# A change to a kernel

A Trainium2 kernel in Tile. Each change is traced through the code before it is run; then its result is given, and at the end why.

## The reference

~~~python
import jax, jax.numpy as jnp
from jax import lax
import numpy as np
D_MODEL = 1024
BATCH = 1
SEQ = 1024
DEPTH = 1
CHUNK = 64
Q_BLOCK = 128
HEAD_DIM = 64
FOX_HEADS = 8
SB_HEADS = 8
FOX_WIDTH = FOX_HEADS * HEAD_DIM
SB_WIDTH = SB_HEADS * HEAD_DIM
MIX_WIDTH = FOX_WIDTH + SB_WIDTH
IN_SPLITS = (FOX_WIDTH, FOX_WIDTH, FOX_WIDTH, FOX_WIDTH, FOX_HEADS,
             SB_WIDTH, SB_WIDTH, SB_WIDTH, SB_WIDTH)
IN_WIDTH = 4 * FOX_WIDTH + FOX_HEADS + 4 * SB_WIDTH
DEEPNORM_ALPHA = (2.0 * DEPTH) ** 0.25
DEEPNORM_BETA = (8.0 * DEPTH) ** -0.25
LN_EPS = 1e-5
kernel_name = "hybrid_fox_stickbreaking_deepnorm_adaln"
def _layer_norm(x, gain=None, bias=None):
    xf = x.astype(jnp.float32)
    mu = jnp.mean(xf, axis=-1, keepdims=True)
    var = jnp.mean(jnp.square(xf - mu), axis=-1, keepdims=True)
    y = (xf - mu) * lax.rsqrt(var + LN_EPS)
    if gain is not None:
        y = y * gain.astype(jnp.float32) + bias.astype(jnp.float32)
    return y
def _split_columns(h):
    outs, off = [], 0
    for w in IN_SPLITS:
        outs.append(h[..., off:off + w])
        off += w
    return outs
def _to_heads(t, n_heads):
    b, s, _ = t.shape
    return t.reshape(b, s, n_heads, HEAD_DIM).transpose(0, 2, 1, 3)
def _from_heads(t):
    b, h, s, d = t.shape
    return t.transpose(0, 2, 1, 3).reshape(b, s, h * d)
def _fox_block(q, k, v, f_q, f_k, q_pos, k_pos):
    scale = HEAD_DIM ** -0.5
    s = jnp.einsum('bhqd,bhkd->bhqk', q, k).astype(jnp.float32) * scale
    s = s + (f_q[..., :, None] - f_k[..., None, :])
    causal = k_pos[None, :] <= q_pos[:, None]
    s = jnp.where(causal, s, -jnp.inf)
    p = jax.nn.softmax(s, axis=-1)
    return jnp.einsum('bhqk,bhkd->bhqd', p.astype(v.dtype), v)
def _stick_breaking_block(q, k, v, q_pos, k_pos):
    scale = HEAD_DIM ** -0.5
    z = jnp.einsum('bhqd,bhkd->bhqk', q, k).astype(jnp.float32) * scale
    strict = k_pos[None, :] < q_pos[:, None]
    log_beta = jax.nn.log_sigmoid(z)
    log_keep = jnp.where(strict, jax.nn.log_sigmoid(-z), 0.0)
    later = lax.cumsum(log_keep, axis=3, reverse=True) - log_keep
    w = jnp.where(strict, jnp.exp(log_beta + later), 0.0)
    return jnp.einsum('bhqk,bhkd->bhqd', w.astype(v.dtype), v)
def setup_inputs(seed: int = 0) -> dict:
    key = jax.random.key(seed)
    ks = jax.random.split(key, 16)
    x = jax.random.normal(ks[0], (BATCH, SEQ, D_MODEL), jnp.float32)
    c = jax.random.normal(ks[1], (BATCH, D_MODEL), jnp.float32)
    w_ada = jax.random.normal(ks[2], (DEPTH, D_MODEL, 3 * D_MODEL), jnp.float32) * (0.5 * D_MODEL ** -0.5)
    b_ada = 0.02 * jax.random.normal(ks[3], (DEPTH, 3 * D_MODEL), jnp.float32)
    col_scale = []
    for idx, w in enumerate(IN_SPLITS):
        is_value = idx in (2, 6)
        col_scale.append(jnp.full((w,), DEEPNORM_BETA if is_value else 1.0, jnp.float32))
    col_scale = jnp.concatenate(col_scale)
    w_in = jax.random.normal(ks[4], (DEPTH, D_MODEL, IN_WIDTH), jnp.float32) * (D_MODEL ** -0.5) * col_scale
    b_f = 2.0 + 0.5 * jax.random.normal(ks[5], (DEPTH, FOX_HEADS), jnp.float32)
    w_out = jax.random.normal(ks[6], (DEPTH, MIX_WIDTH, D_MODEL), jnp.float32) * (MIX_WIDTH ** -0.5) * DEEPNORM_BETA
    ln_g = 1.0 + 0.02 * jax.random.normal(ks[7], (DEPTH, D_MODEL), jnp.float32)
    ln_b = 0.02 * jax.random.normal(ks[8], (DEPTH, D_MODEL), jnp.float32)
    return {"x": x, "c": c, "w_ada": w_ada, "b_ada": b_ada, "w_in": w_in, "b_f": b_f,
            "w_out": w_out, "ln_g": ln_g, "ln_b": ln_b}
def reference(x, c, w_ada, b_ada, w_in, b_f, w_out, ln_g, ln_b):
    dtype = x.dtype
    seq = x.shape[1]
    n_blocks = seq // Q_BLOCK
    pos = jnp.arange(seq, dtype=jnp.int32)
    for layer in range(DEPTH):
        mod = jax.nn.silu(c) @ w_ada[layer] + b_ada[layer]
        shift = mod[:, :D_MODEL]
        scale = mod[:, D_MODEL:2 * D_MODEL]
        gate = mod[:, 2 * D_MODEL:]
        u = (_layer_norm(x) * (1.0 + scale[:, None, :].astype(jnp.float32))
             + shift[:, None, :].astype(jnp.float32)).astype(dtype)
        h = u @ w_in[layer]
        fq, fk, fv, fg, ff, sq, sk, sv, sg = _split_columns(h)
        log_f = jax.nn.log_sigmoid(ff.astype(jnp.float32) + b_f[layer].astype(jnp.float32))
        f_cum = jnp.cumsum(log_f, axis=1).transpose(0, 2, 1)
        fq, fk, fv = _to_heads(fq, FOX_HEADS), _to_heads(fk, FOX_HEADS), _to_heads(fv, FOX_HEADS)
        sq, sk, sv = _to_heads(sq, SB_HEADS), _to_heads(sk, SB_HEADS), _to_heads(sv, SB_HEADS)
        fox_out, sb_out = [], []
        for i in range(n_blocks):
            qs, ke = i * Q_BLOCK, (i + 1) * Q_BLOCK
            q_pos, k_pos = pos[qs:ke], pos[:ke]
            fox_out.append(_fox_block(fq[:, :, qs:ke], fk[:, :, :ke], fv[:, :, :ke],
                                      f_cum[:, :, qs:ke], f_cum[:, :, :ke], q_pos, k_pos))
            sb_out.append(_stick_breaking_block(sq[:, :, qs:ke], sk[:, :, :ke], sv[:, :, :ke],
                                                q_pos, k_pos))
        y_fox = _from_heads(jnp.concatenate(fox_out, axis=2)) * jax.nn.silu(fg)
        y_sb = _from_heads(jnp.concatenate(sb_out, axis=2)) * jax.nn.silu(sg)
        y = jnp.concatenate([y_fox, y_sb], axis=-1) @ w_out[layer]
        resid = DEEPNORM_ALPHA * x.astype(jnp.float32) + gate[:, None, :].astype(jnp.float32) * y.astype(jnp.float32)
        x = _layer_norm(resid, ln_g[layer], ln_b[layer]).astype(dtype)
    return x
_drawn_inputs = setup_inputs
def setup_inputs(seed=0):
    import zlib
    import numpy as np
    out = dict(_drawn_inputs(seed))
    spreads = {}
    factors = {'b_ada': 8.0, 'b_f': 64.0, 'ln_g': 8.19, 'ln_b': 8.56}
    for name, (base, spread) in spreads.items():
        noise = np.random.default_rng([zlib.crc32(name.encode()), seed]).standard_normal(out[name].shape)
        drawn = base * np.exp(spread * noise) if base else spread * noise
        out[name] = __import__('jax').numpy.asarray(drawn.astype(out[name].dtype))
    for name, factor in factors.items():
        out[name] = (out[name] * factor).astype(out[name].dtype)
    return out
~~~

## The kernel

This version passes the check below. Parts that the changes do not touch are left out, as marked.

~~~python
from contextlib import ExitStack
import concourse.bass as bass
import concourse.tile as tile
from concourse import mybir
from concourse.masks import make_identity
from concourse._compat import with_exitstack
F32 = mybir.dt.float32
F32R = mybir.dt.float32r
AF = mybir.ActivationFunctionType
ALU = mybir.AluOpType
P = 128
SEQ = 1024
D = 1024
NB = 8
NPAIR = 8
# ... lines 16 to 22 left out
def tile_hybrid_layer(
# ... lines 24 to 35 left out
    w_out: bass.AP,
# ... lines 37 to 39 left out
):
    nc = tc.nc
    cp = ctx.enter_context(tc.tile_pool(name="const", bufs=1))
    sb = ctx.enter_context(tc.tile_pool(name="sb", bufs=1))
    ps = ctx.enter_context(tc.tile_pool(name="ps", bufs=1, space=bass.MemoryType.PSUM))
    dr = ctx.enter_context(tc.tile_pool(name="dr", bufs=1, space=bass.MemoryType.DRAM))
    def big(tag, bufs, name, dt=F32, shape=None):
        return sb.tile(shape or [P, 1024], dt, tag=tag, bufs=bufs, name=name)
    def att_tile(name, dt=F32):
        return big("att", 6, name, dt)
    def pt_tile(which, name, dt=F32R, shape=None):
        return big("pth" if which == 0 else "ptl", 3, name, dt, shape)
    def acc_tile(name):
        return ps.tile([P, 512], F32, tag="acc", bufs=2, name=name)
    def pv_tile(name, other=False):
        return ps.tile([P, 512], F32, tag="fl" if other else "pv", bufs=1, name=name)
    def t_tile(name):
        return ps.tile([P, 512], F32, tag="T", bufs=2, name=name)
    def s_tile(name):
        return ps.tile([P, 2, 512], F32, tag="S", bufs=1, name=name)
    RING = 5
# ... lines 61 to 68 stand in the diff
        stack = ExitStack()
        for i in instructions:
            stack.enter_context(tc.issue_after(i.ins))
        return stack
    ident = cp.tile([P, P], F32, tag="ident", name="ident")
    make_identity(nc, ident)
    causal = cp.tile([P, P], F32, tag="causal", name="causal")
    nc.gpsimd.memset(causal, 0.0)
    nc.gpsimd.affine_select(out=causal, in_=causal, pattern=[[-1, P]], base=0,
                            channel_multiplier=1, compare_op=ALU.is_ge, fill=MASKED)
    ones = cp.tile([P, 1], F32, tag="ones", name="ones")
    nc.gpsimd.memset(ones, 1.0)
    half = cp.tile([P, 1], F32R, tag="half", name="half")
    nc.gpsimd.memset(half.bitcast(F32), 0.5)
    qz = [[cp.tile([P, P], F32R, tag=f"qz{h}{b}", name=f"qz{h}{b}") for b in range(2)] for h in range(2)]
# ... lines 84 to 98 stand in the diff
    def ring_w(key):
        return [sb.tile([P, 528], F32R, tag=tag, bufs=RING, name=f"{tag}_{key}") for tag in ("whi", "wlo")]
    def fetch_w(key, src, n, scale=None, home=None):
        raw = raw_tile(f"raw_{key}")[:, :n]
        nc.sync.dma_start(raw, src)
        if scale is not None:
            nc.gpsimd.tensor_tensor(raw, raw, scale, op=ALU.mult)
        hi, lo = home or ring_w(key)
        nc.gpsimd.tensor_scalar(hi[:, :n], raw, 1.0, 1.0, op0=ALU.mult, op1=ALU.mult)
        nc.gpsimd.tensor_tensor(lo[:, :n], raw, hi.bitcast(F32)[:, :n], op=ALU.subtract)
        return hi, lo
    def fetch_half(p, m, h):
        return fetch_w(f"{p}_{m}_{h}", w_qkg[p, m, h], 512)
# ... lines 112 to 116 left out
    c_sb = cp.tile([P, NB], F32, tag="c_sb", name="c_sb")
    nc.scalar.dma_start(c_sb, c_t)
    xt, wss_sb = [], []
    def load_x(t):
        xi = att_tile(f"x_{t}") if t < 6 else pt_tile(0, f"x_{t}", F32)
        nc.sync.dma_start(xi, x[t * P:(t + 1) * P, :])
        xt.append(xi)
    def load_ss(kb):
        t = sb.tile([P, 2, D], F32, tag="v", bufs=3, name=f"wss_{kb}")
        for a in ((0, 1), (1, 2)):
            nc.sync.dma_start(t[:, a[0]:a[1], :], w_ss[kb, :, a[0]:a[1], :])
        wss_sb.append(t)
    bss_sb = cp.tile([P, NB, 2], F32, tag="bss", name="bss_sb")
    sc = cp.tile([P, NB], F32, tag="sc", name="sc")
    nc.scalar.activation(sc, c_sb, AF.Sigmoid)
    nc.gpsimd.tensor_tensor(sc, sc, c_sb, op=ALU.mult)
# ... lines 133 to 137 left out
    def ln_finish(st, name, with_eps=False):
        mv = sb.tile([P, 2], F32, tag="mv", bufs=3, name=f"mv_{name}")
        joined["last"] = nc.vector.bn_aggr(mv, st)
        rs = sb.tile([P, 2], F32, tag="rs", bufs=3, name=f"rs_{name}")
# ... lines 142 to 161 left out
    def norm_x(t, a=0, b=D):
        mv, rs = norm[t]
        xs = xt[t][:, a:b]
        if t in NORM_ON:
            return NORM_ON[t].tensor_scalar(xs, xs, mv[:, 0:1], rs[:, 0:1], op0=ALU.subtract, op1=ALU.mult)
        return nc.scalar.activation(xs, xs, AF.Identity, scale=rs[:, 0:1], bias=rs[:, 1:2])
    def mod_term(kb, i):
        w = wss_sb[kb][:, i, :].rearrange("p (a b) -> p a b", a=2)
        return nc.vector.tensor_tensor_reduce(out=w, in0=sc_all, in1=w, op0=ALU.mult, op1=ALU.add, scale=1.0,
                                              scalar=bss_sb[:, kb, i:i + 1], accum_out=modc[:, kb, i:i + 1])
    xT = {}
    def u_turn(kb, a=0, b=512, tp=None, tiles=None):
        tp = xT[kb, a] = tp or t_tile(f"xT_{kb}_{a}")
        for t in tiles or range(a // P, b // P):
            nc.tensor.transpose(tp[:, t * P - a:t * P - a + P], xt[t][:, kb * P:(kb + 1) * P], ident)
    def u_high(kb, a=0, b=512):
        return nc.scalar.activation(u_hi[kb][:, a:b], xT[kb, a][:, :b - a], AF.Identity,
                                    scale=modc[:, kb, 0:1], bias=modc[:, kb, 1:2])
    def u_full(kb, a=0, b=512):
        full = xT[kb, a][:, :b - a]
        return nc.scalar.activation(full, full, AF.Identity, scale=modc[:, kb, 0:1], bias=modc[:, kb, 1:2])
# ... lines 183 to 185 left out
    def u_rest(kb, a=0, b=512):
        return nc.vector.tensor_tensor(u_lo[kb][:, a:b], xT.pop((kb, a))[:, :b - a],
                                       u_hi[kb].bitcast(F32)[:, a:b], op=ALU.subtract)
    def evac_q(p, ch, acc, qst, heads):
        s = slice(ch * 512, ch * 512 + 512)
        for h in heads:
            r = slice(h * HD, h * HD + HD)
            o = slice((1 - h) * HD, (1 - h) * HD + HD)
            nc.scalar.activation(qst[h][r, s], acc[r, :], AF.Copy, scale=SCALE)
            nc.vector.scalar_tensor_tensor(qst[h][o, s], acc[r, :], SCALE, qst[h].bitcast(F32)[r, s],
                                           op0=ALU.mult, op1=ALU.subtract)
    def evac_k(p, ch, acc, kst, klo, heads):
        s = slice(ch * 512, ch * 512 + 512)
        for h in heads:
            r = slice(h * HD, h * HD + HD)
            o = slice((1 - h) * HD, (1 - h) * HD + HD)
            first = nc.scalar.copy(kst[h][r, s], acc[r, :])
            kf = kst[h].bitcast(F32)
            nc.sync.dma_start(kf[o, s], kf[r, s])
            if p not in CASTS_FIRST:
                last = nc.vector.tensor_tensor(klo[r, s], acc[r, :], kf[r, s], op=ALU.subtract)
        if p in CASTS_FIRST:
            for h in heads:
                r = slice(h * HD, h * HD + HD)
                last = nc.vector.tensor_tensor(klo[r, s], acc[r, :], kst[h].bitcast(F32)[r, s], op=ALU.subtract)
# ... lines 211 to 218 stand in the diff
        s = slice(ch * 512, ch * 512 + 512)
        nc.tensor.matmul(acc, hi[:, c], u_hi[kt][:, s], start=(kt == 0), stop=False)
        nc.tensor.matmul(acc, hi[:, c], u_lo[kt][:, s], start=False, stop=False)
        nc.tensor.matmul(acc, lo[:, c], u_hi[kt][:, s], start=False, stop=(kt == NB - 1))
    qst, kst, klo, sgt, vt = {}, {}, {}, {}, {}
    def make_q(p):
        qst[p] = [big("q", 4, f"q_{p}_{h}", F32R) for h in range(2)]
    def make_k(p):
        kst[p] = [big("k", 4, f"k_{p}_{h}", F32R) for h in range(2)]
        klo[p] = big("kl", 2, f"kl_{p}", F32R)
    def make_g(p):
        sgt[p] = big("sg", 2, f"sg_{p}")
    def evac_m(p, m, ch, acc, heads=(0, 1)):
        if m == 0:
            evac_q(p, ch, acc, qst[p], heads)
        elif m == 1:
            return evac_k(p, ch, acc, kst[p], klo[p], heads)
        else:
            evac_g(p, ch, acc, sgt[p])
    def gen_m(p, m):
        tiles = fetch_m(p, m)
        yield
        (make_q, make_k, make_g)[m](p)
        for ch in ((1, 0) if m == 2 and p >= 4 else (0, 1)):
            acc = acc_tile(f"m_{p}_{m}_{ch}")
            for kt in range(NB):
                m_step(acc, tiles, kt, ch)
                if kt == NB - 1:
                    evac_m(p, m, ch, acc)
                if kt % 2 == 1:
                    yield
    fsb = cp.tile([P, 8, NB], F32, tag="fsb", name="fsb")
    flf = cp.tile([P, 1 + 8 * NB], F32, tag="flf", name="flf")
    nc.gpsimd.memset(flf[:, 0:1], 0.0)
    later = cp.tile([P, 8, NB], F32, tag="later", name="later")
    nc.gpsimd.memset(later, 1.0)
    nc.gpsimd.memset(later[:, :, 0:1], 0.0)
    def make_v(g):
        for p in (2 * g, 2 * g + 1):
            vt[p] = sb.tile([P, NB, 256], F32R, tag="v", bufs=3, name=f"v_{p}")
    v_last = []
    def v_tile(g, t, acc, quarters):
        n = 264 if g == 1 else 256
        ts_ = slice(t * P, (t + 1) * P)
        for kt in range(NB):
            hi, lo = quarters[kt // 2]
            s = slice((kt % 2) * n, (kt % 2) * n + n)
            nc.tensor.matmul(acc[:, :n], u_hi[kt][:, ts_], hi[:, s], start=(kt == 0), stop=False)
            nc.tensor.matmul(acc[:, :n], u_lo[kt][:, ts_], hi[:, s], start=False, stop=False)
# ... lines 268 to 279 left out
    def gen_v(g, quarters=None, tiles=range(NB)):
        n = 264 if g == 1 else 256
        if quarters is None:
            quarters = []
            for h in range(4):
                src = w_vf[h] if g == 1 else w_v[g - (g > 1), h]
# ... lines 286 to 389 left out
    def att_transpose(u):
# ... lines 391 to 393 left out
        for g in range((i // 4) + 1):
# ... lines 395 to 398 left out
            hi, lo = st_pt[p, h, j, g]
# ... lines 400 to 403 left out
            t3 = tp[:, :n * P].rearrange("p (a b) -> p a b", a=n)
# ... lines 405 to 408 left out
        acc = pv_tile(f"pv_{p}_{h}_{j}")
# ... lines 410 to 432 left out
    def chain(gens):
        for g in gens:
            yield from g
    def beside(main, side):
        for x_ in main:
            next(side, None)
            yield
        for _ in side:
            pass
    START = ((0, 0), (0, 1), (0, 2), (1, 0), (1, 1))
    NW = 4
    xt_early = t_tile("xT_early")
    acc0 = [t_tile("st_q0"), acc_tile("st_k0"), acc_tile("st_g0"), pv_tile("st_q1"), pv_tile("st_k1", True)]
    raw_w, split, split_at, used = {}, {}, {}, [0]
# ... lines 447 to 453 left out
    def load_w4(kb, n=1):
        raw = start_raw(n).rearrange("p (m c) -> p m c", m=NW)
        src = w_qkg.rearrange("p m h k c -> (p m) h k c")[0:NW, kb // 4, :, kb % 4 * P:(kb % 4 + n) * P]
# ... lines 457 to 459 left out
    def load_w1(h):
        raw = start_raw(1)
        nc.sync.dma_start(raw, w_qkg[START[NW][0], START[NW][1], h])
        raw_w["h", h] = raw.rearrange("p (m c) -> p m c", m=4)
    def start_split(key):
        n = len(split)
        if n < RING:
            hi, lo = ring_w(f"st{n}")
        else:
            home = (pt_tile(1, f"hw_{n}") if n < RING + 3 else pt_tile(0, f"hw_{n}") if n == RING + 3
                    else big("sg", 2, f"hw_{n}", F32R))
            hi, lo = home[:, :512], home[:, 512:]
        split[key] = hi, lo
# ... lines 473 to 477 left out
    def start_steps(ns, accs, kb, a=0, b=512, parts=(0, 1)):
        s = slice(a, b)
        w = {}
        for n in ns:
            hi, lo = split[("k", kb) if n < NW else ("h", kb // 4)]
            at = n if n < NW else kb % 4
# ... lines 484 to 488 left out
        if 1 in parts:
            for n in ns:
                nc.tensor.matmul(accs[n], w[n][0], u_lo[kb][:, s], start=False, stop=(kb == NB - 1))
    def busy(n):
        for _ in range(n):
# ... lines 494 to 528 left out
    with after(rounded):
        norm_x(3, FIRST, D)
    start_split(("k", 1))
    load_ss(4)
    load_w4(4, 2)
    for p in range(2):
        make_q(p)
        make_k(p)
# ... lines 537 to 544 stand in the diff
            v0_home.update({m: (home[:, 2 * m], home[:, 2 * m + 1]) for m in range(2)})
        v0_raw[n] = start_raw(1)
        nc.sync.dma_start(v0_raw[n], w_v[0, n])
    def v0_split(n):
        hi, lo = v0_w[n] = v0_home[n]
        nc.scalar.copy(hi, v0_raw[n])
        nc.gpsimd.tensor_tensor(lo, v0_raw[n], hi.bitcast(F32), op=ALU.subtract)
    for kb in range(NB):
# ... lines 553 to 559 left out
        start_steps(ALL[:4], acc0, kb, parts=(0,))
        u_turn(kb + 1, tp=xt_early if kb else acc0[NW])
        with after(split_at["k", kb + 1][0]):
            high = u_high(kb + 1)
        if kb == 0:
            with after(high):
                start_split(("h", 0))
            high = split_at["h", 0][0]
        with after(high):
# ... lines 569 to 575 left out
        if kb == 0:
            start_steps(ALL[:4], acc0, kb, parts=(1,))
        else:
            if kb == 1:
                start_steps(ALL[4:], acc0, 0)
            start_steps(ALL[4:], acc0, kb, parts=(0,))
            start_steps(ALL, acc0, kb, parts=(1,))
# ... lines 583 to 614 left out
    def gate_term(kt, h):
        s = slice(h * 512, h * 512 + 512)
        if kt == 0:
            nc.gpsimd.tensor_scalar(gate[:, s], wg[kt][:, s], sc[:, 0:1], 1.0, op0=ALU.mult, op1=ALU.mult)
        else:
            nc.gpsimd.tensor_scalar(wg[kt][:, s], wg[kt][:, s], sc[:, kt:kt + 1], 1.0, op0=ALU.mult, op1=ALU.mult)
            nc.gpsimd.tensor_tensor(gate[:, s], gate[:, s], wg[kt][:, s], op=ALU.add)
    def gen_gate():
        parts = [pt_tile(0, f"gate_{x}") for x in range(2)]
        nc.scalar.copy(parts[0], gate)
        nc.gpsimd.tensor_tensor(parts[1], gate, parts[0].bitcast(F32), op=ALU.subtract)
        for _ in range(GATE):
            yield
        for h in range(2):
            s = slice(h * 512, h * 512 + 512)
            gp = t_tile(f"gate_{h}")
            for part in range(2):
                nc.tensor.matmul(gp, half.to_broadcast([P, P]), parts[part][:, s], start=(part == 0), stop=(part == 1))
            nc.vector.scalar_tensor_tensor(gate[:, s], bg[:, s], 0.5, gp, op0=ALU.mult, op1=ALU.add)
            yield
# ... lines 635 to 639 left out
    def v_first(t, acc):
        for _ in v_tile(0, t, acc, v0_w):
            pass
    v_first(0, late_acc[:, 0, :])
    with after(*v_last):
        for t in (5, 6, 7):
            norm_x(t)
    v_first(1, t_tile("v_0_1"))
    v_first(2, late_acc[:, 1, :])
# ... lines 649 to 654 stand in the diff
        if kb + 2 < NB:
            rounded = late_round(kb + 2)
        start_steps(range(2), acc1, kb, 512, 1024)
        if kb < 4:
            load_gate(kb)
            gate_term(kb, 0)
            gate_term(kb, 1)
        if kb == 3:
# ... lines 663 to 668 left out
            nc.sync.dma_start(bg, b_gate.to_broadcast([P, D]))
# ... lines 670 to 674 left out
    for n in range(5):
# ... lines 676 to 679 left out
        if n == 2:
            floor.append(ps.tile([P, 512], F32, tag="fl", bufs=1, name="floor"))
            nc.vector.memset(floor[0][:, :512 - P], 0.0)
            nc.scalar.copy(floor[0][:, 512 - P:], ident)
    bf_sb = cp.tile([P, 8], F32, tag="bf", name="bf_sb")
# ... lines 685 to 688 left out
    def gen_forget():
        logs = forget_logs()
        for _ in range(FROW):
            yield
        yield from forget_rows(logs)
    wop = {}
    def load_op(name, jp, tags):
        o = OPS.index(name)
        pair = []
        for x_ in range(2):
            tag = tags[x_]
            t = big(tag, {"q": 4, "k": 4, "pth": 3, "ptl": 3}.get(tag, 1), f"w{name}_{jp}_{x_}", F32R)
            nc.sync.dma_start(t.bitcast(F32), wo_dr[o, x_, jp])
            pair.append(t)
        wop[name, jp] = pair
    def w_of(name, j, a=0, b=512):
        at = j % 2 * 512
        return (t[:, at + a:at + b] for t in wop[name, j // 2])
    LOW, HIGH = slice(0, 512), slice(512, 1024)
    def take(key, src):
# ... lines 709 to 799 stand in the diff
        nc.sync.dma_start(lgb[0][0], ln_g.to_broadcast([P, D]))
        nc.sync.dma_start(lgb[0][1], ln_b.to_broadcast([P, D]))
    ps_ln = []
    def ln_to_psum():
        both = s_tile("ps_gain")
        ps_ln.append([both[:, c, :] for c in range(2)])
        ps_ln.append([t_tile(f"ps_bias_{c}") for c in range(2)])
        for i in range(2):
# ... lines 808 to 855 stand in the diff
        acc = acc[:, :b - a]
        nc.tensor.matmul(acc, yh, hi, start=j == 0, stop=False)
        nc.tensor.matmul(acc, yl, hi, start=False, stop=False)
        nc.tensor.matmul(acc, yh, lo, start=False, stop=j == 3)
    lower, upper, c1, u2 = {}, {}, {}, []
    def load_rows(t):
        lower[t] = big("k" if t < 2 else "q", 4, f"r_{4 + t}")
        nc.sync.dma_start(lower[t], x[(4 + t) * P:(5 + t) * P, :])
# ... lines 864 to 871 stand in the diff
            stats[t] = sb.tile([P, 3, 6], F32, tag="st", bufs=3, name=f"st_b{t}")[:, :n, :]
        nc.vector.bn_stats(stats[t][:, h, :], r[:, s])
    def lower_done(t):
        r, row = lower[t], 4 + t
        def small(name):
            return sb.tile([P, 2], F32, tag="rs", bufs=3, name=f"{name}_{row}")
        sums, rs, squares = small("sums"), small("rs"), [pv_tile(f"sq_{x_}_{row}", x_) for x_ in range(2)]
        mv = sb.tile([P, 2], F32, tag="mv", bufs=3, name=f"mv_{row}")
        nc.scalar.activation(r, r, AF.Identity, accum_out=sums[:, 0:1])
        nc.gpsimd.tensor_scalar(mv[:, 0:1], sums[:, 0:1], -1.0 / D, 1.0, op0=ALU.mult, op1=ALU.mult)
        for x_, s in enumerate((LOW, HIGH)):
            nc.scalar.activation(squares[x_], r[:, s], AF.Square, bias=mv[:, 0:1],
                                 accum_out=(sums[:, 1:2], mv[:, 1:2])[x_])
        nc.gpsimd.tensor_tensor(rs[:, 0:1], sums[:, 1:2], mv[:, 1:2], op=ALU.add)
        nc.gpsimd.tensor_scalar(rs[:, 0:1], rs[:, 0:1], 1.0 / D, EPS, op0=ALU.mult, op1=ALU.add)
        nc.gpsimd.tensor_tensor(rs[:, 0:1], rs[:, 0:1], mhalf, op=ALU.pow)
        nc.gpsimd.tensor_tensor(rs[:, 1:2], mv[:, 0:1], rs[:, 0:1], op=ALU.mult)
        nc.scalar.activation(r, r, AF.Identity, scale=rs[:, 0:1], bias=rs[:, 1:2])
    def lower_out(t):
        r, row = lower[t], 4 + t
        for s in (LOW, HIGH):
            nc.gpsimd.tensor_tensor(r[:, s], r[:, s], lgb[0][0][:, s], op=ALU.mult)
            nc.vector.tensor_tensor(r[:, s], r[:, s], lgb[0][1][:, s], op=ALU.add)
        nc.sync.dma_start(out[row * P:(row + 1) * P, :], r)
    def upper_start(t):
        for s, part in ((LOW, c1[t // 2][:, t % 2 * 512:][:, :512]), (HIGH, u2[t // 2][:, t % 2])):
            nc.vector.scalar_tensor_tensor(upper[t][:, s], upper[t][:, s], ALPHA, part,
                                           op0=ALU.mult, op1=ALU.add)
    def upper_done(t):
        r = upper[t]
        final = t == 0
        mv, rs = ln_finish(stats[t], f"b{t}", with_eps=final)
        for a, b in ((0, 512), (512, 832)) if final else ((0, 512), (512, 1024)):
            gain, bias = (ps_ln[i][a // 512][:, :b - a] for i in range(2))
            nc.vector.scalar_tensor_tensor(r[:, a:b], r[:, a:b], mv[:, 0:1], gain,
                                           op0=ALU.subtract, op1=ALU.mult)
            nc.vector.scalar_tensor_tensor(r[:, a:b], r[:, a:b], rs[:, 0:1], bias,
                                           op0=ALU.mult, op1=ALU.add)
            nc.sync.dma_start(out[t * P:(t + 1) * P, a:b], r[:, a:b])
        if final:
            e = slice(832, 1024)
            nc.gpsimd.tensor_scalar(rs[:, 1:2], mv[:, 0:1], rs[:, 0:1], -1.0, op0=ALU.mult, op1=ALU.mult)
            nc.scalar.activation(r[:, e], r[:, e], AF.Identity, scale=rs[:, 0:1], bias=rs[:, 1:2])
            nc.gpsimd.tensor_tensor(r[:, e], r[:, e], lgb[0][0][:, e], op=ALU.mult)
            nc.vector.tensor_tensor(r[:, e], r[:, e], ps_ln[1][1][:, 832 - 512:], op=ALU.add)
            nc.sync.dma_start(out[t * P:(t + 1) * P, e], r[:, e])
    def gen_first_half():
        for p0 in (0, 2):
            ts = (p0, p0 + 1)
            accs = {t: acc_tile(f"p1_{t}") for t in ts}
            for jp in range(2):
                for t in ts:
                    for j in (2 * jp, 2 * jp + 1):
                        block_step(accs[t], "A11", "B11", t, j)
                        yield
# ... lines 927 to 933 stand in the diff
                    y_big("A22", jp)
            for t in ts:
                acc = acc_tile(f"p7_{t}")
                for j in range(4):
                    block_step(acc, "S3", "T3", t, j)
# ... lines 939 to 945 stand in the diff
    def product(acc, yname, wname, t):
        for j in range(4):
            block_step(acc, yname, wname, t, j)
            yield
    def gen_second_half():
        u2[:] = [pt_tile(x_, f"u2_{x_}", F32, [P, 2, 512]) for x_ in range(2)]
        for p0 in (0, 2):
            ts = (p0, p0 + 1)
            for t in ts:
                acc = acc_tile(f"p6_{t}")
                yield from product(acc, "S2", "T2", t)
                nc.vector.tensor_tensor(u2[t // 2][:, t % 2], c1[t // 2][:, t % 2 * 512:][:, :512], acc, op=ALU.add)
                for s in (LOW, HIGH):
                    add_to(lower[t], s, u2[t // 2][:, t % 2])
            if p0 == 2:
                for jp in range(2):
                    load_op("B22", jp, (("u6", "v6"), ("u7", "v7"))[jp])
                for j in range(3):
                    y_ring("S4", j)
# ... lines 965 to 976 stand in the diff
                    upper_start(3 - t)
                    lower_out(t - 2)
        ln_to_psum()
    def gen_last():
        for t in range(3, -1, -1):
            final = t == 0
# ... lines 983 to 985 left out
            for j in range(4):
                block_step(acc, "A12", "B21", t, j)
                yield
            add_to(upper[t], LOW, acc)
            groups = ((0, 256), (256, 512)) if final else ((0, 512),)
            row_stats(upper[t], t, 0, LOW, 1 + len(groups))
            if final:
                nc.gpsimd.tensor_scalar_add(stats[t][:, 0, 2:3], stats[t][:, 0, 2:3], EPS * D)
            for g, (a, b) in enumerate(groups):
                acc = acc_tile(f"p3_{t}_{a}")
                for j in range(4):
# ... lines 997 to 1003 stand in the diff
        tiles = fetch_m(p, 2)
        yield
        make_g(p)
        accs = [acc_tile(f"m_{p}_2_{ch}") for ch in range(2)]
        for kt in range(NB):
            for ch in (1, 0):
                m_step(accs[ch], tiles, kt, ch)
            if kt == NB - 1:
                for ch in (1, 0):
                    evac_m(p, 2, ch, accs[ch])
            name, jp = (("B11", 0), ("B11", 1), ("T3", 0), ("T3", 1), ("S3", 0), ("S3", 1), ("T2", 0), ("T2", 1))[kt]
            (y_two if name == "S3" else load_op)(name, jp, (f"u{kt}", f"v{kt}"))
            yield
    fillers = chain([
        beside(chain([gen_v(0, v0_w, range(4, NB)), gen_m(1, 2)]), gen_gate()),
        gen_m(2, 0), gen_m(2, 1), gen_v(1),
        beside(chain([gen_m(2, 2), gen_m(3, 0), gen_m(3, 1), gen_m(3, 2)]), gen_forget()),
        beside(chain([gen_m(4, 0), gen_m(4, 1), gen_v(2),
# ... lines 1022 to 1028 stand in the diff
    LEAD = 2
    LAG = 2
    W0 = 100.0
# ... lines 1032 to 1045 stand in the diff
        if p < NPAIR - 1:
            return [(p, h, i) for h in range(2) for i in reversed(range(NB))]
        return [(p, h, i + d) for i in reversed(range(0, NB, 2)) for h in range(2) for d in (1, 0)]
    units = [u for p in range(NPAIR) for u in order(p)]
    want = [0.0]
    for p in range(NPAIR):
        size = [W0 + u[2] + 1 for u in order(p)]
        if p == NPAIR - 1:
            size = [1] * G7 + [0] * (16 - G7)
        for w in size:
            for _ in range(2):
                want.append(want[-1] + FILL[p] * w / (2 * sum(size)))
# ... lines 1058 to 1064 stand in the diff
            if k == 16 * 4 - 1:
                load_fb(0)
                load_fb(1)
            if k == 0:
                att_query(units[0])
            with after(*last_evac if k == 0 else ()):
                att_scores(units[k], units[k + 1] if k + 1 < len(units) else None)
            if k == 16 * 4 - 1:
                ps_causal.append(ps.tile([P, 512], F32, tag="fl", bufs=1, name="ps_causal"))
                nc.scalar.copy(ps_causal[0][:, :P], causal)
# ... lines 1075 to 1077 left out
            if 4 <= p < NPAIR - 1 and i == 0:
                load_fb(2 * (p - 4) + h + 2)
        fill(want[2 * k + LEAD + 1])
        while ready:
            att_pv(*ready.pop(0))
        if LAG <= k < len(units) + LAG:
            u = units[k - LAG]
            att_transpose(u)
            seen.add(u)
            if (u[0], u[1], u[2] ^ 1) in seen:
                ready.append((u[0], u[1], u[2] // 2))
        fill(want[2 * k + LEAD + 2])
        if k >= LAST + OUT0:
            for _ in range(TAIL[min(k - LAST - OUT0, len(TAIL) - 1)]):
# ... lines 1092 to 1109 stand in the diff
_OUTS = [((1024, 1024), 'float32')]
def _layout(i):
    import numpy as np
    w_ada, b_ada, w_in, w_out = (np.asarray(i[k])[0] for k in ('w_ada', 'b_ada', 'w_in', 'w_out'))
    a = {}
    a['x'] = np.asarray(i['x'])[0]
# ... lines 1116 to 1134 left out
    a['w_out'] = np.concatenate([w_out[512:], w_out[:512]], 0)
# ... lines 1136 to 1138 left out
def kernel(**inputs):
# ... lines 1140 to 1142 left out
    from concourse import mybir as _mybir
    from concourse.bass_utils import run_bass_kernel_spmd as _run
    nc = _bacc.Bacc("TRN2", target_bir_lowering=False, num_devices=1, dynamic_dma_scratch_size=2048)
    arrays, args = {}, []
    for name, v in _layout(inputs).items():
        a = _np.ascontiguousarray(v)
        arrays[f"in_{name}_dram"] = a
        args.append(nc.dram_tensor(f"in_{name}_dram", a.shape, _mybir.dt.from_np(a.dtype), kind="ExternalInput").ap())
    for i, (shape, dtype) in enumerate(_OUTS):
        dt = _mybir.dt.from_np(_np.dtype(dtype))
        args.append(nc.dram_tensor(f"out_{i}_dram", shape, dt, kind="ExternalOutput").ap())
# ... lines 1154 to 1157 left out
~~~

## The check

Each version is built for the chip and then run in the instruction-level simulator with its race detector on. The run must end, and the outputs must be finite and agree with the reference within bounds. A version can fail by a data race, a semaphore race, a deadlock, NaN or inf, wrong values, a read of memory that it has not written, or a refusal by the build. The simulator fills memory that was never written with NaN and refuses most reads of bytes that still belong to an earlier tile. Tile gives a tile its slot at its first write; tiles of one tag take their slots in the order in which the code first writes them, while other ready work may be reordered; a deadlock over slots is found when the kernel is built.

## Change 1, to the kernel above

~~~diff
--- before.py
+++ after.py
@@ -61,8 +61,7 @@
     WARM = (1, 1, 0, 0, 0)
     NORM_ON = {6: nc.vector, 7: nc.vector}
     FROW = 12
-    SPACE = 3
-    YSPACE = 2
+    SPACE = 2
     GATE = 3
     CASTS_FIRST = (2, 7)
     def after(*instructions):
@@ -84,15 +83,13 @@
     for h in range(2):
         for t in qz[h]:
             nc.gpsimd.memset(t.bitcast(F32), 0.0)
-    gate = cp.tile([P, D], F32, tag="gate", name="gate")
     mhalf = cp.tile([P, 1], F32, tag="mhalf", name="mhalf")
     nc.gpsimd.memset(mhalf, -0.5)
     y_dr = dr.tile([NPAIR, P, SEQ], F32, tag="y_dr", name="y_dr")
     OPS = ("B11", "T3", "T2", "T4", "T1", "B21", "B22")
     wo_dr = dr.tile([len(OPS), 2, 2, P, D], F32, tag="wo_dr", name="wo_dr")
-    YOPS = ("A11", "S3", "S2", "A22", "S1", "A12", "S4")
-    yo_dr = dr.tile([len(YOPS), 2, P, 2, 2, 512], F32, tag="yo_dr", name="yo_dr")
-    s_dr = dr.tile([4, P, 512], F32, tag="s_dr", name="s_dr")
+    b_dr = {n: dr.tile([4, P, 512], F32, tag=f"b_{n}", name=f"b_{n}") for n in ("B11", "B22", "T1", "T3", "T2", "T4")}
+    s_dr = {n: dr.tile([4, P, 512], F32, tag=f"s_{n}", name=f"s_{n}") for n in ("S1", "S2", "S3", "S4")}
     f_dr = dr.tile([8, SEQ], F32, tag="f_dr", name="f_dr")
     def raw_tile(name):
         return sb.tile([P, 528], F32, tag="wraw", bufs=3, name=name)
@@ -211,8 +208,9 @@
         return first, last
     def evac_g(p, ch, acc, sg):
         s = slice(ch * 512, ch * 512 + 512)
-        nc.scalar.activation(sg[:, s], acc, AF.Tanh, scale=0.5)
-        nc.vector.scalar_tensor_tensor(sg[:, s], sg[:, s], 1.0, acc, op0=ALU.add, op1=ALU.mult)
+        sign = 1.0 if ch else -1.0
+        nc.scalar.activation(sg[:, s], acc, AF.Tanh, scale=0.5 * sign)
+        nc.vector.scalar_tensor_tensor(sg[:, s], sg[:, s], sign, acc, op0=ALU.add, op1=ALU.mult)
     def m_step(acc, tiles, kt, ch):
         hi, lo = tiles[kt // 4]
         c = slice((kt % 4) * P, (kt % 4) * P + P)
@@ -537,8 +535,9 @@
     ALL = range(NW + 1)
     v0_w, v0_raw = {}, {}
     spare = big("sg", 2, "v0_w2", F32R)
+    home3 = big("gate", 1, "v0_w3", F32R)
     v0_home = {2: (spare[:, :512], spare[:, 512:]),
-               3: [sb.tile([P, 528], F32R, tag="wraw", bufs=3, name=f"v0_w3_{x}")[:, :512] for x in range(2)]}
+               3: [home3[:, x * 512:x * 512 + 512] for x in range(2)]}
     def v0_load(n):
         if n == 0:
             home = sb.tile([P, 4, 512], F32R, tag="v", bufs=3, name="v0_home")
@@ -649,6 +648,7 @@
     late_round(0)
     rounded = late_round(1)
     v_first(3, acc_tile("v_0_3"))
+    gate = big("gate", 1, "gate")
     acc1 = [late_acc[:, 0, :], late_acc[:, 1, :]]
     evacs = [(2, 0), (3, 0), (3, 1), (4, 0), (4, 1)]
     for kb in range(NB):
@@ -709,91 +709,92 @@
         raw = raw_tile(f"raw_{key}")[:, :512]
         nc.sync.dma_start(raw, src)
         return raw
-    def less(out, a, b):
-        nc.vector.tensor_tensor(out, a, b, op=ALU.subtract)
-        return out
-    def cast(hi, lo, raw, engine=None):
-        nc.scalar.copy(hi, raw)
-        (engine or nc.gpsimd).tensor_tensor(lo, raw, hi.bitcast(F32), op=ALU.subtract)
+    def add_in(out, src):
+        nc.gpsimd.dma_start(out, src, accum_op=ALU.add, max_dma_last_dim=2048)
+    def copied(out, src):
+        nc.sync.dma_start(out, src)
+    def cast(hi, lo, raw, high=None):
+        if high is nc.gpsimd:
+            nc.gpsimd.tensor_scalar(hi, raw, 1.0, 1.0, op0=ALU.mult, op1=ALU.mult)
+        else:
+            nc.scalar.copy(hi, raw)
+        nc.gpsimd.tensor_tensor(lo, raw, hi.bitcast(F32), op=ALU.subtract)
+    def pause(n):
+        for _ in range(n):
+            yield
+    def send(where, pair):
+        for x_, t in enumerate(pair):
+            nc.sync.dma_start(where[x_], t.bitcast(F32))
     def gen_split_out():
-        def fetch(pr, h, key):
-            s = slice(h * 512, h * 512 + 512)
-            raw = take(f"o{key}", w_out[pr * P:(pr + 1) * P, s])
-            nc.gpsimd.tensor_tensor(raw, raw, gate[:, s], op=ALU.mult)
-            return raw
-        def store(name, j, raw):
+        state = {}
+        def load(key, src):
+            state["next"] = take(f"o{key}", src)
+        def flush():
+            for where, what in state.pop("out", ()):
+                nc.sync.dma_start(where, what)
+        def split(name, j, raw, high):
             hi, lo = (t[:, :512] for t in ring_w(f"o{name}{j}"))
-            cast(hi, lo, raw)
+            cast(hi, lo, raw, high)
             at = slice(j % 2 * 512, j % 2 * 512 + 512)
-            for x_, t in enumerate((hi, lo)):
-                nc.sync.dma_start(wo_dr[OPS.index(name), x_, j // 2, :, at], t.bitcast(F32))
-        def pause(n=SPACE):
-            for _ in range(n):
-                yield
-        for j in range(4):
-            cur = fetch(j, 0, f"a{j}")
-            store("B11", j, cur)
-            yield from pause()
-            new = fetch(j, 1, f"b{j}")
-            cur = less(new, new, cur)
-            store("T1", j, cur)
-            yield from pause()
-            new = fetch(4 + j, 1, f"c{j}")
-            store("B22", j, new)
-            cur = less(new, new, cur)
-            yield from pause()
-            store("T2", j, cur)
-            yield from pause()
-            new = fetch(j, 0, f"d{j}")
-            store("T3", j, less(new, cur, new))
-            yield from pause()
-            new = fetch(4 + j, 0, f"e{j}")
-            store("B21", j, new)
-            new = less(new, new, cur)
-            yield from pause()
-            store("T4", j, new)
-            yield from pause()
-    def y_stage(name, j, raw, engine=None):
-        hi, lo = (t[:, :512] for t in ring_w(f"y{name}{j}"))
-        cast(hi, lo, raw, engine or nc.vector)
-        for x_, t in enumerate((hi, lo)):
-            nc.sync.dma_start(yo_dr[YOPS.index(name), j // 2, :, j % 2, x_], t.bitcast(F32))
-    def gen_y_first():
-        for j in range(4):
-            a = take(f"A11{j}", y_dr[j, :, LOW])
-            y_stage("A11", j, a)
-            for _ in range(YSPACE):
-                yield
-            b = take(f"A21{j}", y_dr[j, :, HIGH])
-            less(b, a, b)
-            nc.sync.dma_start(s_dr[j], b)
-            y_stage("S3", j, b)
-            for _ in range(YSPACE):
-                yield
-    def until(steps):
-        while done[0] < steps:
-            yield
-    def gen_y_pair(j, space):
-        a = take(f"A22{j}", y_dr[4 + j, :, HIGH])
-        y_stage("A22", j, a)
-        yield
-        b = take(f"A21{j}", y_dr[j, :, HIGH])
-        nc.vector.tensor_tensor(b, a, b, op=ALU.add)
-        y_stage("S1", j, b)
-        for _ in range(space):
-            yield
-        b = take(f"S3{j}", s_dr[j])
-        less(b, a, b)
-        y_stage("S2", j, b)
-        for _ in range(space):
-            yield
-        a = take(f"A12{j}", y_dr[4 + j, :, LOW])
-        y_stage("A12", j, a)
-        yield
-        less(b, a, b)
-        y_stage("S4", j, b)
-        for _ in range(space):
-            yield
+            return [(wo_dr[OPS.index(name), x_, j // 2, :, at], t.bitcast(F32)) for x_, t in enumerate((hi, lo))]
+        jobs = []
+        for k in range(2):
+            for j in range(4):
+                for name, h in ((("B11", 0), ("B12", 1)), (("B21", 0), ("B22", 1)))[k]:
+                    jobs.append((name, j, w_out[(4 * k + j) * P:(4 * k + j + 1) * P, HIGH if h else LOW], h))
+            jobs.append(None)
+        keep = {"B11": ("B11",), "B12": ("T1", "T3"), "B21": ("T4",), "B22": ("B22", "T2")}
+        order_ = [j for j in jobs if j]
+        load(order_[0][0] + str(order_[0][1]), order_[0][2])
+        for n, (name, j, src, h) in enumerate(order_):
+            yield from pause(SPACE)
+            flush()
+            raw = state.pop("next")
+            if n + 1 < len(order_):
+                load(order_[n + 1][0] + str(order_[n + 1][1]), order_[n + 1][2])
+            if n in (0, 8):
+                flip = gate[:, HIGH] if n == 0 else gate
+                nc.gpsimd.tensor_scalar(flip, flip, -1.0, 1.0, op0=ALU.mult, op1=ALU.mult)
+            nc.gpsimd.tensor_tensor(raw, raw, gate[:, HIGH if h else LOW], op=ALU.mult)
+            out = [(b_dr[d][j], raw) for d in keep[name]]
+            if name != "B12":
+                out += split(name, j, raw, BHIGH)
+            state["out"] = out
+            if n == 9:
+                add_in(b_dr["T1"], b_dr["B11"])
+        yield from pause(SPACE)
+        flush()
+        yield from pause(SPACE)
+        add_in(b_dr["T3"], b_dr["B22"])
+        add_in(b_dr["T2"], b_dr["T1"])
+        yield from pause(SPACE)
+        order_ = [(name, j) for name in STAGED for j in range(4)]
+        load("T30", b_dr["T3"][0])
+        for n, (name, j) in enumerate(order_):
+            yield from pause(SPACE)
+            flush()
+            raw = state.pop("next")
+            if n + 1 < len(order_):
+                load("%s%d" % order_[n + 1], b_dr[order_[n + 1][0]][order_[n + 1][1]])
+            state["out"] = split(name, j, raw, None)
+            if n == 2:
+                add_in(b_dr["T4"], b_dr["T2"])
+        yield from pause(SPACE)
+        flush()
+    def sums_first():
+        copied(s_dr["S1"], y_dr[0:4, :, HIGH])
+        copied(s_dr["S3"], y_dr[0:4, :, HIGH])
+    def sums_third():
+        add_in(s_dr["S3"], y_dr[0:4, :, LOW])
+    def sums_copy():
+        copied(s_dr["S2"], s_dr["S3"])
+    def sums_low(a, b):
+        for n in ("S1", "S2"):
+            add_in(s_dr[n][a:b], y_dr[4 + a:4 + b, :, HIGH])
+    def sums_last(a, b):
+        copied(s_dr["S4"][a:b], s_dr["S2"][a:b])
+    def sums_high(a, b):
+        add_in(s_dr["S4"][a:b], y_dr[4 + a:4 + b, :, LOW])
     lgb = {}
     def load_ln():
         lgb[0] = [att_tile(f"ln_{x_}") for x_ in "gb"]
@@ -808,48 +809,25 @@
             for c in range(2):
                 nc.scalar.copy(ps_ln[i][c], lgb[0][i][:, c * 512:c * 512 + 512])
     yop = {}
+    SOURCE = {"A11": lambda j: y_dr[j, :, LOW], "A22": lambda j: y_dr[4 + j, :, HIGH],
+              "A12": lambda j: y_dr[4 + j, :, LOW]}
+    def y_src(name, j):
+        return SOURCE[name](j) if name in SOURCE else s_dr[name][j]
+    def y_split(name, j, pair):
+        hi, lo = yop[name, j, "t"] = pair
+        nc.sync.dma_start(lo.bitcast(F32), y_src(name, j))
+        cast(hi, lo, lo.bitcast(F32))
     def y_big(name, jp):
-        t = yop[name, jp] = sb.tile([P, 2, 2, 512], F32R, tag="v", bufs=3, name=f"y{name}_{jp}")
-        nc.sync.dma_start(t.bitcast(F32), yo_dr[YOPS.index(name), jp])
+        t = sb.tile([P, 2, 2, 512], F32R, tag="v", bufs=3, name=f"y{name}_{jp}")
         for d in range(2):
-            yop[name, 2 * jp + d, "t"] = [t[:, d, x_, :] for x_ in range(2)]
-    def y_two(name, jp, tags, parts=2):
-        o = YOPS.index(name)
-        pair = []
-        for x_, tag in enumerate(tags):
-            t = big(tag, 4 if tag in "qk" else 1, f"y{name}_{jp}_{x_}", F32R)
-            t3 = t.rearrange("p (a b) -> p a b", a=2)
-            nc.sync.dma_start(t3.bitcast(F32)[:, :parts], yo_dr[o, jp, :, :parts, x_])
-            pair.append(t3)
+            y_split(name, 2 * jp + d, [t[:, d, x_, :] for x_ in range(2)])
+    def y_two(name, jp, tags):
+        pair = [big(tag, 4 if tag in "qk" else 1, f"y{name}_{jp}_{x_}", F32R).rearrange("p (a b) -> p a b", a=2)
+                for x_, tag in enumerate(tags)]
         for d in range(2):
-            yop[name, 2 * jp + d, "t"] = [t[:, d] for t in pair]
-    def y_ring(name, j, load=True):
-        pair = yop[name, j, "t"] = [t[:, :512] for t in ring_w(f"{name}_{j}")]
-        if load:
-            for x_, t in enumerate(pair):
-                nc.sync.dma_start(t.bitcast(F32), yo_dr[YOPS.index(name), j // 2, :, j % 2, x_])
-    held = []
-    def last_pair_low():
-        a = take("A22_3", y_dr[7, :, HIGH])
-        y_stage("A22", 3, a, nc.gpsimd)
-        b = take("A21_3", y_dr[3, :, HIGH])
-        nc.gpsimd.tensor_tensor(b, a, b, op=ALU.add)
-        y_stage("S1", 3, b, nc.gpsimd)
-        b = take("S3_3", s_dr[3])
-        less(b, a, b)
-        y_ring("S2", 3, False)
-        cast(*yop["S2", 3, "t"], b)
-        held.append(b)
-    def last_pair_high(c):
-        s2 = held[0]
-        if len(held) == 1:
-            held.append(raw_tile("A12_3"))
-            y_ring("S4", 3, False)
-        a = held[1]
-        nc.sync.dma_start(a[:, c], y_dr[7, :, c])
-        cast(*(t[:, c] for t in yop["A12", 3, "t"]), a[:, c])
-        nc.gpsimd.tensor_tensor(s2[:, c], a[:, c], s2[:, c], op=ALU.subtract)
-        cast(*(t[:, c] for t in yop["S4", 3, "t"]), s2[:, c])
+            y_split(name, 2 * jp + d, [t[:, d] for t in pair])
+    def y_ring(name, j):
+        y_split(name, j, [t[:, :512] for t in ring_w(f"{name}_{j}")])
     def block_step(acc, yname, wname, t, j, a=0, b=512):
         yh, yl = (v[:, t * P:(t + 1) * P] for v in yop[yname, j, "t"])
         hi, lo = w_of(wname, j, a, b)
@@ -864,8 +842,8 @@
     def load_upper(t):
         upper[t] = att_tile(f"r_{t}")
         nc.sync.dma_start(upper[t], x[t * P:(t + 1) * P, :])
-    def add_to(r, s, acc):
-        nc.vector.tensor_tensor(r[:, s], r[:, s], acc, op=ALU.add)
+    def add_to(r, s, acc, op=ALU.add):
+        nc.vector.tensor_tensor(r[:, s], r[:, s], acc, op=op)
     stats = {}
     def row_stats(r, t, h, s, n=2):
         if h == 0:
@@ -927,7 +905,7 @@
                     if jp:
                         if t % 2 == 0:
                             c1[t // 2] = big(("sg", "kl")[t // 2], 2, f"c1_{t // 2}")
-                        nc.scalar.copy(c1[t // 2][:, t % 2 * 512:][:, :512], accs[t])
+                        nc.scalar.mul(c1[t // 2][:, t % 2 * 512:][:, :512], accs[t], -1.0)
             if p0 == 2:
                 for jp in range(2):
                     load_op("T4", jp, (("u0", "v0"), ("u1", "v1"))[jp])
@@ -939,7 +917,7 @@
                     yield
                 for s in (LOW, HIGH):
                     nc.vector.scalar_tensor_tensor(lower[t][:, s], lower[t][:, s], ALPHA, acc,
-                                                   op0=ALU.mult, op1=ALU.add)
+                                                   op0=ALU.mult, op1=ALU.subtract)
         for jp in range(2):
             load_op("T1", jp, (("u2", "v2"), ("u3", "v3"))[jp])
             y_two("S1", jp, (("u4", "v4"), ("u5", "v5"))[jp])
@@ -965,12 +943,12 @@
             for t in ts:
                 acc = acc_tile(f"p4_{t}")
                 yield from product(acc, "A22", "T4", t)
-                add_to(lower[t], LOW, acc)
+                add_to(lower[t], LOW, acc, ALU.subtract)
             for t in ts:
                 acc = acc_tile(f"p5_{t}")
                 yield from product(acc, "S1", "T1", t)
-                add_to(lower[t], HIGH, acc)
-                add_to(u2[t // 2], t % 2, acc)
+                add_to(lower[t], HIGH, acc, ALU.subtract)
+                add_to(u2[t // 2], t % 2, acc, ALU.subtract)
                 lower_done(t)
                 if p0 == 2:
                     upper_start(t)
@@ -997,7 +975,7 @@
                     block_step(acc, "S4", "B22", t, j, a=a, b=b)
                     yield
                 s = slice(512 + a, 512 + b)
-                add_to(upper[t], s, acc[:, :b - a])
+                add_to(upper[t], s, acc[:, :b - a], ALU.subtract)
                 row_stats(upper[t], t, 1 + g, s)
             upper_done(t)
     def gen_last_g(p):
@@ -1022,7 +1000,7 @@
                       gen_m(4, 2), gen_m(5, 0), gen_m(5, 1), gen_m(5, 2),
                       gen_m(6, 0), gen_m(6, 1), gen_v(3), gen_m(6, 2),
                       gen_m(7, 0), gen_m(7, 1)]),
-               chain([gen_split_out(), gen_y_first(), until(168), gen_y_pair(0, 2), until(203), gen_y_pair(1, 2)])),
+               gen_split_out()),
         gen_last_g(7),
     ])
     FILL = (18, 36, 34, 34, 36, 36, 29, 8)
@@ -1032,14 +1010,26 @@
     OUT0 = 4
     TAIL = (2, 2, 2, 2, 2, 2, 4, 4, 4, 4, 8)
     G7 = 6
-    PREP = {0: lambda: y_big("A11", 0), 3: lambda: y_big("A11", 1), 11: last_pair_low,
-            6: lambda: y_ring("S2", 0), 7: lambda: y_ring("S2", 1), 8: lambda: y_ring("S2", 2)}
-    third = gen_y_pair(2, 1)
+    LAST = 16 * (NPAIR - 1)
+    STAGED = ("T3", "T2", "T4", "T1")
+    BHIGH = nc.gpsimd
     done = [0]
     def fill(want):
         while done[0] < want:
             done[0] += 1
             next(fillers, None)
+    def last_low():
+        sums_low(3, 4)
+        y_ring("S2", 3)
+        sums_last(3, 4)
+    PREP = [(16 * 4 + 5, sums_first), (16 * 4 + 12, sums_third), (16 * 5 + 2, sums_copy),
+            (16 * 6 + 7, lambda: sums_low(0, 2)), (16 * 6 + 9, lambda: sums_last(0, 2)),
+            (16 * 6 + 11, lambda: sums_high(0, 2)),
+            (LAST, lambda: y_big("A11", 0)), (LAST + 3, lambda: y_big("A11", 1)),
+            (LAST + 5, lambda: sums_low(2, 3)), (LAST + 7, lambda: sums_last(2, 3)),
+            (LAST + 9, lambda: sums_high(2, 3)),
+            (LAST + 6, lambda: y_ring("S2", 0)), (LAST + 7, lambda: y_ring("S2", 1)), (LAST + 8, lambda: y_ring("S2", 2)),
+            (LAST + 12, last_low)]
     def order(p):
         if p < 4:
             return [(p, h, i) for h in range(2) for i in range(NB)]
@@ -1058,7 +1048,6 @@
     want += [want[-1]] * 16
     seen = set()
     ready = []
-    LAST = 16 * (NPAIR - 1)
     tail = chain([gen_first_half(), gen_second_half(), gen_last()])
     for k in range(len(units) + LAG + 1):
         if k < len(units):
@@ -1092,18 +1081,18 @@
                 next(tail, None)
         if 3 <= k - LAST < 7:
             load_rows(k - LAST - 3)
-        if 2 <= k - LAST < 9:
-            next(third, None)
-        if k - LAST in PREP:
-            PREP[k - LAST]()
+        for at, what in PREP:
+            if at == k:
+                what()
     load_ln()
     for jp in range(2):
         load_op("B21", jp, ("pth", "ptl"))
-        y_two("A12", jp, ("qk"[jp],) * 2, 2 - jp)
     for t in range(4):
         load_upper(t)
-    last_pair_high(slice(256, 512))
-    last_pair_high(slice(0, 256))
+    sums_high(3, 4)
+    y_ring("S4", 3)
+    for jp in range(2):
+        y_two("A12", jp, ("qk"[jp],) * 2)
     for _ in tail:
         pass
     pe_order.__exit__(None, None, None)
~~~

### Trace

1. Hunks in order.
 - `SPACE` 3 to 2, `YSPACE` gone.
 - `gate` leaves pool `const`; `yo_dr` goes; `b_dr` and four `s_dr` DRAM tiles [4,128,512] arrive.
 - `evac_g` takes a sign per chunk.
 - `v0_home[3]` moves from two `wraw` slots to `home3`, tag "gate", bufs 1.
 - `gate = big("gate", 1, "gate")` is made after `v_first(3, ...)`.
 - `gen_split_out` is rewritten with accumulating GpSimd DMAs; the `sums_*` helpers and `y_split` replace the `y_stage` path.
 - Signs change in `c1`, P7, P4, P5 and P3.
 - The filler chain loses the y generators; `PREP` becomes a list of (k, action); the tail is rearranged.

2. Signs on the A side. For `ch` 0, `(tanh(-a/2) - 1) * acc` is minus the old value, so the LOW tokens of `y_dr` are negated. This gives A11' = -A11 and A12' = -A12, with A21 and A22 unchanged. S1 = A21 + A22. S3' = A21 + A11' = -S3. S2 = S3' + A22 = A21 + A22 - A11, as before. S4' = S2 + A12' = -S4.

3. Signs on the B side. At n = 0 the HIGH gate flips, so B11 is plus and B12 is minus. At n = 8 the whole gate flips, so B21 is minus and B22 is plus. T1' = B11 - B12 = -T1. T3 = B22 - B12 keeps its sign. T2 = B22 + T1' is the old T2. T4' = -B21 + T2 = -T4.

4. Products. P1' = -P1, and `nc.scalar.mul(..., -1.0)` undoes it. P7', P5', P4' and P3' are negative, and each is now subtracted. P6 = S2·T2 is plus and is added. P2' = (-A12)(-B21) is plus and is added. The algebra closes for all four quadrants.

5. Order of the B sums. `add_in(b_dr["T1"], b_dr["B11"])` comes at n = 9; the last B12 (n = 7) is flushed at n = 8. T3 += B22 and T2 += T1 follow the flush of n = 15. T4 += T2 comes at staged n = 2, and T4 is first loaded when n = 7 prefetches n = 8. These are DRAM pool tiles, so Tile tracks the dependencies, which supplies the semaphore wait that the Trainium skill's DMA page requires between an accumulate and another access to its bytes.

6. Order of the A sums. Pairs 0 to 3 have their PV by k = 66; `sums_first` is at 69. Pairs 4 and 5 finish near 98; `sums_low(0, 2)` is at 103. Pair 6 finishes near 114; `sums_low(2, 3)` is at 117. Pair 7 takes i = 7,6,7,6,5,4,5,4 first, so its HIGH half is transposed by LAST+9 and multiplied by LAST+10; `last_low` is at LAST+12. S1 is read after about 48 tail steps, at LAST+16. LOW of pair 7 is read after the loop. Every writer comes earlier in the code.

7. New operands. `y_split` loads `lo.bitcast(F32)`, ScalarE writes `hi`, and GpSimd subtracts in place; all of it is SBUF. DMA accumulate is issued from GpSimd, as the DMA page requires. The `max_dma_last_dim` argument and the 2048 scratch size cannot be judged from the printed lines.

8. Ring and raw slots. In the split, raw n is flushed at n+1 before raw n+2 is loaded, so two of three `wraw` slots are held. At the end, S2 0..3 and S4 3 fill the five ring pairs; S4 0..2 come after the last P6 product, when S2 is no longer read. Nothing stays held there.

9. Tag "gate", one slot. First occupant: `home3`, written by `v0_split(3)`. Second: `gate`, first written by `gate_term(0, 0)` in the late loop. Who still reads `home3` after that? `v_first` covers tiles 0 to 3 only. The fillers start with `gen_v(0, v0_w, range(4, NB))`, and `v_tile` takes `quarters[kt // 2]`, so kt = 6 and 7 of tiles 4 to 7 read `v0_w[3]`, which is `home3` unless the lines left out replace it. Tile's release depends on all accessors, so in that case the write of `gate` waits for tile 7's matmuls, which stand later in the code.

10. Does anything before tile 7 need `gate`? `beside` advances `gen_gate` once per step of `gen_v`. Its first step does `nc.scalar.copy(parts[0], gate)`; its fourth (GATE = 3) issues `nc.tensor.matmul(gp, ...)`. The yields inside `v_tile` are left out. The FILL total of 231 less 171 steps of `gen_m` and `gen_last_g` leaves about 60, which fits two steps per V tile, eight for tiles 4 to 7. So the gate matmul is traced before tiles 6 and 7.

11. The cycle, if `v0_w[3]` is still `home3`: gate matmul, `parts`, `gate`, release of `home3`, tile 7 matmuls, and back to the gate matmul if TensorE keeps code order. A second link would have the same form: `parts` take two of three "pth" slots at filler step 1, so the first attention tile, later in code order, queues behind them, and its PV matmuls also precede tile 7 in the code. Step 9's wait was absent before, because `gate` had its own slot in `const`.

12. Can reordering break it? The V matmuls need only `u_hi`, `u_lo`, weights and an accumulator, so a free scheduler could hoist them. `pe_order.__exit__(None, None, None)` shows that a context named for TensorE order stays open to the end of the tail; its entry is left out. If it holds TensorE to code order, no hoist is possible.

13. Weighing. Signs, sums and DMA order close. The one open fault is the shared "gate" slot, whose second tile is needed before the first tile's last readers if `v0_w[3]` is still `home3`. The forecast is a slot deadlock found at build. A pass remains possible if `pe_order` leaves TensorE free to advance tiles 6 and 7.

Verdict before the run: it deadlocks (chance of passing: 42 in 100).

### Result

The version passed the check.

## Why change 1 passed

A near version produced NaN or inf:

~~~text
NonfiniteError: s_S4_101 has 65536 nan elements, 100%
~~~

From that version to this one:

~~~diff
--- before.py
+++ after.py
@@ -944,5 +944,5 @@
                 acc = acc_tile(f"p4_{t}")
                 yield from product(acc, "A22", "T4", t)
-                add_to(lower[t], LOW, acc)
+                add_to(lower[t], LOW, acc, ALU.subtract)
             for t in ts:
                 acc = acc_tile(f"p5_{t}")
@@ -1023,10 +1023,12 @@
         y_ring("S2", 3)
         sums_last(3, 4)
-    PREP = {16 * 4 + 6: sums_first, 16 * 4 + 9: sums_third, 16 * 4 + 13: sums_copy,
-            16 * 6 + 7: lambda: sums_low(0, 2), 16 * 6 + 9: lambda: sums_last(0, 2), 16 * 6 + 11: lambda: sums_high(0, 2),
-            LAST: lambda: y_big("A11", 0), LAST + 3: lambda: y_big("A11", 1),
-            LAST + 5: lambda: sums_low(2, 3), LAST + 7: lambda: sums_last(2, 3), LAST + 9: lambda: sums_high(2, 3),
-            LAST + 6: lambda: y_ring("S2", 0), LAST + 7: lambda: y_ring("S2", 1), LAST + 8: lambda: y_ring("S2", 2),
-            LAST + 12: last_low}
+    PREP = [(16 * 4 + 5, sums_first), (16 * 4 + 12, sums_third), (16 * 5 + 2, sums_copy),
+            (16 * 6 + 7, lambda: sums_low(0, 2)), (16 * 6 + 9, lambda: sums_last(0, 2)),
+            (16 * 6 + 11, lambda: sums_high(0, 2)),
+            (LAST, lambda: y_big("A11", 0)), (LAST + 3, lambda: y_big("A11", 1)),
+            (LAST + 5, lambda: sums_low(2, 3)), (LAST + 7, lambda: sums_last(2, 3)),
+            (LAST + 9, lambda: sums_high(2, 3)),
+            (LAST + 6, lambda: y_ring("S2", 0)), (LAST + 7, lambda: y_ring("S2", 1)), (LAST + 8, lambda: y_ring("S2", 2)),
+            (LAST + 12, last_low)]
     def order(p):
         if p < 4:
@@ -1080,6 +1082,7 @@
         if 3 <= k - LAST < 7:
             load_rows(k - LAST - 3)
-        if k in PREP:
-            PREP[k]()
+        for at, what in PREP:
+            if at == k:
+                what()
     load_ln()
     for jp in range(2):
~~~

The place where the near version breaks is the S4 chain for block 2. `s_dr["S4"][2]` has one plain writer, `copied(s_dr["S4"][a:b], s_dr["S2"][a:b])`, reached through `(LAST + 7, lambda: sums_last(2, 3))`. After it, `sums_high(2, 3)` at LAST+9 accumulates A12 into the same block.

In the near version `PREP` was a dict with the key `LAST + 7` twice: first `sums_last(2, 3)`, then `y_ring("S2", 1)`. Python keeps the last value, so the copy was never issued. The accumulate then read unwritten DRAM, which the simulator fills with NaN. The message fits: 65536 = 128 × 512, one pair's block of `s_S4`. That it is block 2 follows from the keys; the message does not say so.

The list of tuples keeps both entries, and `for at, what in PREP:` runs every entry with `at == k`, in list order. So `sums_low(2, 3)` at LAST+5, the copy at LAST+7 and the accumulate at LAST+9 are all issued. S4 blocks 0 to 2 are loaded by `y_ring("S4", j)` at tail step 65, at LAST+18.

The deciding rule is Python's dict rule applied to the code, plus the NaN fill in the check. The Trainium skill's DMA page states that an accumulate reads its destination.

On a chip. No chip run of this version is shown, and a pass in the simulator leaves that open.

The trace in hindsight. Steps 9 to 13 built a deadlock on a link that is not there. `home3` and `gate` share one slot, but in the late loop at kb = 3, in lines left out, `v0_w.update(...)` fetches quarters 2 and 3 again with `fetch_w` into ring tiles, so the `v0_w[3]` that V tiles 4 to 7 read is not `home3`. Step 10 inferred two yields per tile from the FILL total, and step 11 needed TensorE held to code order, which step 12 took from the name `pe_order`. By step 12's own list the matmuls of tiles 6 and 7 wait for nothing that the gate matmul makes, but `pe_order` is `tc.manual_schedule(engines={E.PE})`, which holds TensorE to code order. Hoisting them is not the escape, and none is needed: the last readers of `home3` are V tiles 0 to 3, which stand before the first write of `gate`.

Step 6 listed `sums_low(2, 3)` but never `sums_last(2, 3)`, the one initialiser of S4 block 2, nor the two entries at LAST+7 that the list must keep. It also dated the S1 read by its product. The DRAM load `y_two("S1", jp, ...)` comes at tail step 33, at LAST+14, two units after `last_low` at LAST+12. Step 8 misplaced S4 3: `y_ring("S4", 3)` stands after the loop, so S4 0 to 2 (tail step 65) take ring pairs before it, and the fifth pair beside S2 0 to 3 goes to S4 0. Its conclusion that no slot stays held is not changed by this.

To carry over. Where DMA accumulates build sums in DRAM from a table of scheduled actions, find for each block the plain copy that first writes it and confirm that the table really issues it, with no two actions on one dict key. A slot shared by two tiles is a deadlock only if the earlier tile's last accessors, reads or writes, truly cannot run first.
